# A change to a kernel

A Trainium2 kernel in raw Bass. Each change is traced through the code before it is run; then its result is given, and at the end why.

## The inputs

From the reference program:

~~~python
D_MODEL = 1024
BATCH = 1
SEQ = 256
DEPTH = 1
CHUNK = 64
N_META = 16
Q_BLOCK = 128
N_PAD = Q_BLOCK - N_META
PREFIX = N_PAD + N_META
MIX_WIDTH = D_MODEL
RET_HEADS = 4
RET_DV = (MIX_WIDTH // 2) // RET_HEADS
RET_DK = RET_DV // 2
FOX_HEADS = 8
FOX_DH = (MIX_WIDTH // 2) // FOX_HEADS
D_FF = 2816
CONV_W = 3
ROPE_BASE = 10000.0
EPS = 1e-6
NEG = -1e30
RET_QK = RET_HEADS * RET_DK
RET_V = RET_HEADS * RET_DV
FOX_W = FOX_HEADS * FOX_DH
SPLIT_POINTS = (RET_QK, 2 * RET_QK, 2 * RET_QK + RET_V, 2 * RET_QK + 2 * RET_V,
                2 * RET_QK + 2 * RET_V + FOX_W, 2 * RET_QK + 2 * RET_V + 2 * FOX_W,
                2 * RET_QK + 2 * RET_V + 3 * FOX_W)
IN_WIDTH = 2 * RET_QK + 2 * RET_V + 3 * FOX_W + FOX_HEADS
DEPTH_2 = 2
SB_HEADS = 8
SB_HEAD_DIM = 64
SB_WIDTH = SB_HEADS * SB_HEAD_DIM
CONV_CH = D_MODEL // 2
CONV_K = 31
NORM_EPS = 1e-6
LN_EPS = 1e-5
IN_SIZES = [SB_WIDTH, SB_WIDTH, SB_WIDTH, CONV_CH, CONV_CH, D_MODEL, D_MODEL]
def setup_inputs(seed=0):
    out = dict(first_inputs(seed))
    for name, value in second_inputs(seed + 1).items():
        if name != "x":
            out[name + "_2"] = value
    return out
def setup_inputs(seed=0):
    import zlib
    import numpy as np
    out = dict(_drawn_inputs(seed))
    spreads = {}
    factors = {'ret_norm_g': 5.411,
     'ffn_norm_g': 3.419,
     'conv_b': 5.02,
     'conv_b_2': 3.576,
     'conv_ln_b_2': 6.626}
    for name, (base, spread) in spreads.items():
        noise = np.random.default_rng([zlib.crc32(name.encode()), seed]).standard_normal(out[name].shape)
        drawn = base * np.exp(spread * noise) if base else spread * noise
        out[name] = __import__('jax').numpy.asarray(drawn.astype(out[name].dtype))
    for name, factor in factors.items():
        out[name] = (out[name] * factor).astype(out[name].dtype)
    return out
~~~

## The kernel

This version passes the check below. Parts that the changes do not touch are left out, as marked.

~~~python
from collections import namedtuple
from contextlib import ExitStack
import numpy as np
import concourse.bass as bass
from concourse import mybir
F32 = mybir.dt.float32
F32R = mybir.dt.float32r
ALU = mybir.AluOpType
ACT = mybir.ActivationFunctionType
P = 128
D = 1024
DC = D // P
SEQ, META = 256, 16
T = META + SEQ
FF = 2816
FC = FF // P
LAYERS = 2
RET_H, RET_DK, RET_DV, CHUNK = 4, 64, 128, 64
FOX_H, FOX_DH = 8, 64
SB_H, SB_DH = 8, 64
CONV_W, CONV_K = 3, 31
CC = 4
T_A, T_B = META - CONV_W + 1, META
HALF_D = D // 2
G_FIRST_LAST = 3 + 3 * LAYERS
LAST_SLABS, LAST_HALF = FC, FC // 2
# ... lines 27 to 57 left out
BLK = [(0, 128), (128, 256), (256, 272)]
SB_AT = [16, 288, 0]
SBW, SB_SEG = 432, 144
FOX_A, FOX_B, FOX_W = slice(0, P), slice(P, 3 * P), 3 * P
FOX_MASK = FOX_W + T
FOX_LO = slice(32, 32 + FOX_H)
RET_FROM = [0, 80, 208]
RET_AT = [0, 272, 464]
RETW = 528
# ... lines 67 to 76 left out
PRM_G = 0
PRM_RETG = 80
PRM_WFF = PRM_RETG + RET_H
PRM_CW1 = PRM_WFF + DC * FOX_H
PRM_CB1 = PRM_CW1 + FC * CONV_W
PRM_CW2 = PRM_CB1 + FC
PRM_CB2 = PRM_CW2 + LAYERS * CC * CONV_K
PRM_LNG = PRM_CB2 + LAYERS * CC
PRM_LNB = PRM_LNG + LAYERS * CC
# ... lines 86 to 94 stand in the diff
SC1["ff"] = (SC1["decay"][0], T)
SC1["fe"] = (SC1["decay"][0] + T, T)
SC1["fm"] = (SC1["decay"][0] + 2 * T, T)
SC1_CONST = SC1["prob"][0]
# ... lines 99 to 143 left out
FORGET, TURN_V = 2, 5
FOX_AT = [6, 8, 10, 12, 14]
FOX_PAIRS, TAIL = 4, 4
# ... lines 147 to 152 stand in the diff
def build(nc, hT, meta2, w8, w11, fbias, prm_d, cst1_d, cst_d, gain_d, out_d):
    ctx = ExitStack()
    with ctx:
        def sb(name, shape, dt=F32):
            return ctx.enter_context(nc.sbuf_tensor(name, shape, dt))
        def sem(name):
            return ctx.enter_context(nc.semaphore(name))
# ... lines 160 to 169 left out
        proj = sb("proj", [P, 24, T])
# ... lines 171 to 183 left out
        rinv = sb("rinv", [P, T])
        gmix = sb("gmix", [P, 2 * DC])
        ones = cst[:, 0:P]
        ident = cst[:, P:2 * P]
        signs = proj[:, RG:RG + 4, :].rearrange("p c t -> p (c t)")[:, 0:2 * P + SBW]
        minus_later, minus_ones, hide = signs[:, 0:P], signs[:, P:2 * P], signs[:, 2 * P:]
        def s1(name):
            a, n = SC1[name]
            return scr[:, a:a + n]
# ... lines 193 to 199 stand in the diff
        prob, probT, decay_a = (s1(x).rearrange("p (b n) -> p b n", b=2) for x in ("prob", "probT", "decay"))
        prob_tail = s1("prob")[:, 0:T]
        qz = s1("qz").rearrange("p (c n) -> p c n", c=CC)
        decay_b = proj[:, RET_DECAY:RET_DECAY + 4, :].rearrange("p c t -> p (c t)")[:, 0:2 * RETW].rearrange("p (b n) -> p b n", b=2)
        decays = [decay_a, decay_b]
        vT2 = [s1("prob")[:, 0:3 * P], s1("prob")[:, 3 * P:], s1("qz")[:, 0:3 * P], s1("lf")]
# ... lines 206 to 213 stand in the diff
        keep, attn = (s2(x).rearrange("p (b n) -> p b n", b=2) for x in ("keep", "attn"))
        keep_hi, keep_lo = (ax[:, k, SPARE_KEEP:SPARE_KEEP + 4, :].rearrange("p c t -> p (c t)")[:, 0:2 * SBW]
                            .rearrange("p (b n) -> p b n", b=2) for k in range(2))
# ... lines 217 to 220 left out
        flat = proj[:, :, :].rearrange("p c t -> p (c t)")
# ... lines 222 to 227 left out
        W = [ctx.enter_context(nc.psum_tensor(f"W{i}", [P, 512], F32)) for i in range(4)]
        XP = ctx.enter_context(nc.psum_tensor("XP", [P, 2, 512], F32))
        XQ = ctx.enter_context(nc.psum_tensor("XQ", [P, 2, 512], F32))
        X = [XP[:, 0, :], XP[:, 1, :], XQ[:, 0, :], XQ[:, 1, :]]
        fox_out = XQ[:, :, FOX_W:]
        tail_out = XQ[:, 1, FOX_W:].rearrange("p (c h q) -> p c h q", c=CC, h=2)
        raw_landed = [sem(f"raw_landed{j}") for j in range(4)]
        hi_ready = [sem(f"hi_ready{j}") for j in range(4)]
        lo_ready = [sem(f"lo_ready{j}") for j in range(4)]
        mm_done = sem("mm_done")
        evac_done = sem("evac_done")
        xh_ready, xl_ready = sem("xh_ready"), sem("xl_ready")
        sq_ready, acc_done = sem("sq_ready"), sem("acc_done")
        acc_zero = sem("acc_zero")
        stat_mm, sqrt_ready, r_ready = (sem(x) for x in ("stat_mm", "sqrt_ready", "r_ready"))
        conv_ready, act_ready = sem("conv_ready"), sem("act_ready")
        prod_ready = sem("prod_ready")
        ah_ready, al_ready = sem("ah_ready"), sem("al_ready")
        cv_first, cv_step = sem("cv_first"), sem("cv_step")
        zero_set, warm_set, rest_zero = sem("zero_set"), sem("warm_set"), sem("rest_zero")
        half_landed = sem("half_landed")
        hi_first, lo_first = sem("hi_first"), sem("lo_first")
        h_landed = [sem(f"h_landed{i}") for i in range(DC // 2)]
# ... lines 251 to 264 stand in the diff
                             "rsqrt_ready", "rn_step", "rg_ready", "ro_ready", "ro_hi", "ro_lo"))
        gain_step, gain_ready = sem("gain_step"), sem("gain_ready")
        fin_zero, fin_sq, fin_add, fin_mm, fin_sqrt, fin_ready, fin_h = (
            sem(x) for x in ("fin_zero", "fin_sq", "fin_add", "fin_mm", "fin_sqrt", "fin_ready", "fin_h"))
        meta_sq, meta_sum, meta_h, meta_hi, meta_lo = (
            sem(x) for x in ("meta_sq", "meta_sum", "meta_h", "meta_hi", "meta_lo"))
        wo_half, minus_ready = sem("wo_half"), sem("minus_ready")
        ln_high, ln_low = sem("ln_high"), sem("ln_low")
        sum_hi, sum_lo = sem("sum_hi"), sem("sum_lo")
        glu_sig, u_ready, conv_step = (sem(x) for x in ("glu_sig", "u_ready", "conv_step"))
        v2_mm, v2_ready = sem("v2_mm"), sem("v2_ready")
        z_mm, soft_step, keep_ready, cum_mm, attn_ready, o_mm, o_hi, o_lo, hide_ready, tap_first, keep_high, keep_low = (
            sem(x) for x in ("z_mm", "soft_step", "keep_ready", "cum_mm", "attn_ready", "o_mm", "o_hi", "o_lo",
                             "hide_ready", "tap_first", "keep_high", "keep_low"))
        ln_step, ln_sum, ln_mm, ln_cent, ln_sq, ln_sqrt, ln_rcp, ln_norm, ln_silu, s_hi, s_lo = (
            sem(x) for x in ("ln_step", "ln_sum", "ln_mm", "ln_cent", "ln_sq", "ln_sqrt", "ln_rcp", "ln_norm",
                             "ln_silu", "s_hi", "s_lo"))
        sig_ready, mix_ready, mix_hi, mix_lo = (
            sem(x) for x in ("sig_ready", "mix_ready", "mix_hi", "mix_lo"))
        h_turned, h_moved = sem("h_turned"), sem("h_moved")
        tok_mm, tok_res, tok_sq, pre_ready, tok_gain, tok_root, tok_ready, out_vector, out_scalar, out_sent = (
            sem(x) for x in ("tok_mm", "tok_res", "tok_sq", "pre_ready", "tok_gain", "tok_root", "tok_ready", "out_vector",
# ... lines 287 to 289 left out
            return DC * p
        def first_square(m):
            return (X[0], X[1], W[3])[m % 3][:, 0:T]
# ... lines 293 to 299 stand in the diff
            at = (0, 0, 3 * P, T)[hd]
            return X[hd][0:T - 2 * P, at:at + 64]
        POOL_ALL, SHARED, POOL_NONE = (0, 1, 2, 3), (0, 2), ()
# ... lines 303 to 308 left out
        UP1, WO1, DOWN1 = x_places(T_A, T_B), a_places(T_A), (d_places(T_B), SHARED)
# ... lines 310 to 404 left out
        def _(pool):
            def lo(g, j, place):
                pool.wait_ge(hi_ready[j], g + 1)
                pool.tensor_tensor(low(j, place), packed(j, place), high(j, place).bitcast(F32),
                                   ALU.subtract).then_inc(lo_ready[j], 1)
# ... lines 410 to 415 left out
                for j in SHARED:
                    lo(g, j, UP[0][j])
            def slab_lo(s):
# ... lines 419 to 424 stand in the diff
            pool.wait_ge(gate_step, 1)
            pool.tensor_tensor(wffr[:, 1, :], wff, wffr[:, 0, :].bitcast(F32), ALU.subtract).then_inc(gate_step, 1)
            for s in range(2, 6):
                slab_lo(s)
            pool.wait_ge(ff_step, 2)
            slab_lo(6)
            pool.wait_ge(cst_landed, 32)
            pool.tensor_copy(identr[:, :], ident).then_inc(hide_ready, 1)
            pool.tensor_copy(hider[:, :], hide).then_inc(hide_ready, 1)
            pool.tensor_copy(later_r[:, :], minus_later).then_inc(hide_ready, 1)
            pool.tensor_copy(selr[:, :], ident[0:P, 0:FOX_H]).then_inc(gate_step, 1)
            pool.wait_ge(gate_step, 3)
            pool.tensor_copy(selr[FOX_LO, :], ident[FOX_LO, FOX_LO]).then_inc(gate_step, 1)
            pool.wait_ge(gate_step, 4)
            pool.tensor_copy(tailr[:, :].rearrange("p (h q) -> p h q", h=FOX_H),
                             selr[:, :].bitcast(F32).rearrange("p (h q) -> p h q", q=1).to_broadcast(
                                 [P, FOX_H, T - 2 * P])).then_inc(mask_ready, 1)
            pool.memset(qz[:, :, :], 0.0).then_inc(qz_zero, 1)
            pool.memset(proj[:, FQ:FK + 2 * CC - 1, 0:T_A], 0.0).then_inc(q_zero, 1)
# ... lines 444 to 476 left out
        def _(act):
# ... lines 478 to 485 left out
            def sqrt_stat(p, t=0, fin=False):
                act.wait_ge(stat_mm, p + 1)
                act.activation(rinv[:, t:], X[3][:, t:T], ACT.Sqrt, scale=-1.0 / D if p > 1 else 1.0 / D,
                               bias=eps[:, 1:2] if fin else eps[:, 0:1]).then_inc(sqrt_ready, 1)
# ... lines 490 to 494 left out
            def split_x(p, m, t=0):
                act.activation(xh[:, bass.ds(m, 1), t:], h[:, bass.ds(m, 1), t:], ACT.Copy,
                               scale=prm[:, bass.ds(PRM_G + 8 * p + m, 1)]).then_inc(xh_ready, 1)
            def square(p, m, b, t=0):
                act.activation(sq[:, b, t:], h[:, bass.ds(m, 1), t:], ACT.Square).then_inc(sq_ready, 1)
            def ffn_up(g, f, p, own, nxt, conv=False, t=0, fin=False):
                ta = T_A if conv else t
                def group(i, own, nxt, first=False):
                    for j in range(4):
# ... lines 504 to 508 left out
                        if j % 2 == 0 and conv:
                            act.wait_ge(evac_done, 4 * (g + i) + j + 1)
                            act.activation(actv[:, b, t:], gate[:, b, t:T], ACT.Identity,
                                           scale=prm[:, bass.ds(PRM_CW1 + CONV_W * c, 1)],
                                           bias=prm[:, bass.ds(PRM_CB1 + c, 1)]).then_inc(cv_first, 1)
# ... lines 514 to 528 left out
                if fin:
                    act.wait_ge(fin_mm, 1)
                    act.activation(fin_r[:, T_B:], X[2][:, T_B:T], ACT.Sqrt, scale=1.0 / D,
                                   bias=eps[:, 0:1]).then_inc(fin_sqrt, 1)
# ... lines 533 to 542 left out
            def two_norms_tail(p, m, b, n):
                act.wait_ge(acc_done, DC * p + m - 1)
                act.wait_ge(evac_done, n)
                act.activation(sq[:, b, T_B:], h[:, bass.ds(m, 1), T_B:], ACT.Square,
                               scale=gmix[:, bass.ds(DC + m, 1)]).then_inc(sq_ready, 1)
# ... lines 548 to 550 left out
                act.activation(xh[:, bass.ds(m, 1), T_B:], h[:, bass.ds(m, 1), T_B:], ACT.Copy,
                               scale=gmix[:, bass.ds(m, 1)]).then_inc(xh_ready, 1)
            def meta_split(p):
                act.wait_ge(mm_done, 4 * G_DN1)
                act.wait_ge(m2_landed, 16)
                for m in range(DC):
                    act.activation(xh[:, m, 0:META], m2[:, m, :], ACT.Copy,
                                   scale=prm[:, PRM_G + DC * p + m:PRM_G + DC * p + m + 1]).then_inc(meta_hi, 1)
# ... lines 559 to 626 left out
            act.wait_ge(mm_done, 1)
# ... lines 628 to 633 left out
            def values_on_tokens(b, bank):
                act.wait_ge(vt_mm, b + 1)
                act.wait_ge(rest_zero, 1)
                r = BLK[b][1] - BLK[b][0]
                act.activation(vT[0:r, b, :], X[bank][0:r, :], ACT.Copy).then_inc(vt_ready, 1)
            def tail_query(c):
                act.wait_ge(evac_done, FQ + 2 * c + 1)
                act.wait_ge(qz_zero, 1)
                for half in range(2):
                    p0, q0, w = 64 * half, 2 * (T - 2 * P) * c + (T - 2 * P) * half, T - 2 * P
# ... lines 644 to 658 stand in the diff
                    act.activation(probT[:, 0, :], X[2][:, 0:FOX_W], ACT.Copy).then_inc(ft_ready, 1)
                else:
                    act.activation(probT, XQ[:, :, 0:FOX_W], ACT.Copy).then_inc(ft_ready, 1)
            def fox_hi(i):
                act.wait_ge(fo_mm, i + 1)
                if i == TAIL:
                    for half in range(2):
                        p0 = 64 * half
                        act.activation(ah[p0:p0 + 64, CC:DC, 2 * P:T], tail_out[p0:p0 + 64, :, half, :],
                                       ACT.Copy).then_inc(fo_hi, 1)
                else:
                    act.activation(ah[:, CC + i, 0:2 * P].rearrange("p (b n) -> p b n", b=2), fox_out,
                                   ACT.Copy).then_inc(fo_hi, 1)
            def ret_decay(hd):
# ... lines 673 to 679 stand in the diff
                act.wait_ge(rt_mm, hd + 1)
                if hd == 0:
                    act.wait_ge(rs_ready, 3)
                act.activation(vT2[hd], X[2][:, 0:3 * P], ACT.Copy).then_inc(rt_ready, 1)
            def ret_square(hd):
                act.wait_ge(ro_mm, hd + 1)
                act.activation(proj[:, RET_O + hd, :], X[3][:, 0:T], ACT.Copy).then_inc(ro_copy, 1)
                act.activation(proj[:, RET_SQ + hd, :], X[3][:, 0:T], ACT.Square).then_inc(ro_sq, 1)
            def ret_sqrt(hd):
                act.wait_ge(rv_mm, hd + 1)
                act.activation(X[hd % 2][:, 0:T], X[hd % 2][:, 0:T], ACT.Sqrt, scale=1.0 / RET_DV,
                               bias=eps[:, 0:1]).then_inc(rsqrt_ready, 1)
            for s in range(4 * N_QKV1):
# ... lines 693 to 707 left out
                if s == 3:
                    act.wait_ge(ff_step, 1)
                    act.wait_ge(fb_landed, 16)
                    act.activation(fe_s, ff_s, ACT.Abs, bias=fb_s).then_inc(ff_log, 1)
                    act.wait_ge(ff_log, 1)
                    act.activation(fe_s, fe_s, ACT.Exp, scale=-1.0).then_inc(ff_log, 1)
                    act.wait_ge(ff_log, 2)
                    act.activation(X[3][0:FOX_H, 0:T], fe_s, ACT.Ln, bias=1.0).then_inc(ff_log, 1)
                if s - 1 in FOX_AT:
# ... lines 717 to 724 stand in the diff
                if s == RET_S + 1:
                    act.preload_act_table_set("sqrt_and_others")
                if RET_V < s <= RET_V + RET_H:
                    ret_square(s - RET_V - 1)
                if s == RET_V + RET_H - 1:
                    fox_hi(TAIL)
# ... lines 731 to 736 left out
            act.wait_ge(evac_done, 4 * N_QKV1)
            act.wait_ge(rn_step, 6)
            for hd in range(RET_H):
                if hd == RET_H - 1:
                    act.wait_ge(rn_step, 8)
                act.activation(ret_silu(hd), proj[:, RG + hd, T_A:], ACT.Silu).then_inc(rg_ready, 1)
# ... lines 743 to 751 left out
            def mixer(g, l, p, t):
                def first_tap(c):
                    act.wait_ge(u_ready, CC * l + c + 1)
                    act.activation(y[:, c, t:], u[:, c, t:T], ACT.Identity,
                                   scale=prm[:, PRM_CW2 + CC * CONV_K * l + CONV_K * c:PRM_CW2 + CC * CONV_K * l + CONV_K * c + 1],
                                   bias=prm[:, PRM_CB2 + CC * l + c:PRM_CB2 + CC * l + c + 1]).then_inc(tap_first, 1)
# ... lines 758 to 838 left out
                for c in range(CC):
                    act.wait_ge(ln_norm, CC * l + c + 1)
                    act.activation(y[:, c, t:], y[:, c, t:], ACT.Silu, scale=prm[:, PRM_LNG + CC * l + c:PRM_LNG + CC * l + c + 1],
                                   bias=prm[:, PRM_LNB + CC * l + c:PRM_LNB + CC * l + c + 1]).then_inc(ln_silu, 1)
# ... lines 843 to 872 left out
            def token_root(b):
# ... lines 874 to 876 left out
                act.activation(tok_rec[:, b:b + 1], tok_sum[:, k:k + 1], ACT.Sqrt, scale=1.0 / D,
                               bias=tok_pre[:, 2 * b:2 * b + 1]).then_inc(tok_root, 1)
            def token_scale(b):
                act.wait_ge(tok_ready, b + 1)
                act.wait_ge(tok_gain, b + 1)
                act.activation(scaled_t[:, b, 0:CC, :], htok[:, 0:CC, b, :], ACT.Copy,
                               scale=tok_rec[:, b:b + 1]).then_inc(out_scalar, 1)
# ... lines 884 to 902 left out
        def _(dve):
# ... lines 904 to 915 left out
            def scaled(out, bank, n, t=0):
                dve.wait_ge(mm_done, n)
                return dve.tensor_tensor(out, W[bank][:, t:T], rinv[:, t:], ALU.mult)
# ... lines 919 to 1020 left out
            def gains():
                last, first = (prm[:, PRM_G + DC * k:PRM_G + DC * k + DC] for k in (G_FIRST_LAST, 2))
# ... lines 1023 to 1071 left out
            def first_out_proj(g, p, t):
                def add(m):
# ... lines 1074 to 1113 left out
            def lo_part(j, half):
# ... lines 1115 to 1119 left out
                dve.tensor_tensor(low(j, place, a, e), packed(j, place, a, e), high(j, place, a, e).bitcast(F32),
                                  ALU.subtract).then_inc(lo_ready[j] if half else lo_first, 1)
            dve.wait_ge(prm_landed, 16)
            dve.tensor_tensor(wffg[:, :, :], wff_s[:, :, :],
                              prm[:, PRM_G:PRM_G + DC].rearrange("p (k n) -> p k n", n=1).to_broadcast([P, DC, FOX_H]),
                              ALU.mult).then_inc(wffg_ready, 1)
# ... lines 1126 to 1131 left out
                dve.wait_ge(h_landed[m // 2], 16)
                take_lo(0, m)
            lo_part(1, 0)
# ... lines 1135 to 1142 stand in the diff
                dve.wait_ge(ff_step, 1)
                dve.wait_ge(fb_landed, 16)
                dve.tensor_scalar(fm_s, ff_s, fb_s, 0.0, ALU.add, ALU.min).then_inc(ff_step, 1)
# ... lines 1146 to 1183 stand in the diff
                dve.wait_ge(fp_step, i + 1)
                if i == TAIL:
                    dve.tensor_scalar(prob_tail, X[0][:, 0:T], rsinv[:, 0, 0:1], None, ALU.mult).then_inc(fp_ready, 1)
                    return
                for b, cols in enumerate((FOX_A, FOX_B)):
                    w = P * (b + 1)
                    dve.tensor_tensor(prob[:, :, cols], XP[:, :, cols], rsinv[:, :, b:b + 1].to_broadcast([P, 2, w]),
                                      ALU.mult).then_inc(fp_ready, 1)
            def fox_lo(i):
                if i == TAIL:
                    for half in range(2):
                        p0 = 64 * half
                        dve.wait_ge(fo_hi, FOX_PAIRS + half + 1)
                        dve.tensor_tensor(al[p0:p0 + 64, CC:DC, 2 * P:T], tail_out[p0:p0 + 64, :, half, :],
                                          ah[p0:p0 + 64, CC:DC, 2 * P:T].bitcast(F32), ALU.subtract).then_inc(fo_lo, 1)
                    return
                dve.wait_ge(fo_hi, i + 1)
                dve.tensor_tensor(al[:, CC + i, 0:2 * P].rearrange("p (b n) -> p b n", b=2), fox_out,
                                  ah[:, CC + i, 0:2 * P].bitcast(F32).rearrange("p (b n) -> p b n", b=2),
                                  ALU.subtract).then_inc(fo_lo, 1)
# ... lines 1204 to 1207 left out
            def rotary(k, s, dst):
                t = first_token(s)
                a, part = W[s % 4][:, t:T], proj[:, s, t:]
# ... lines 1211 to 1215 left out
                if s % 2:
# ... lines 1217 to 1220 left out
                    dve.tensor_tensor(proj[:, dst + 1, t:], a, proj[:, s - 1, t:], ALU.add).then_inc(evac_done, 2)
# ... lines 1222 to 1227 left out
            def ret_last_weights():
                dve.wait_ge(rs_mm, 2)
                for hd in (2, 0, 1, 3):
                    d = decays[hd // 2][0:T - 2 * P, hd % 2, RET_AT[2]:RETW]
                    dve.scalar_tensor_tensor(d, ret_last(hd), RET_DK ** -0.5, d, ALU.mult, ALU.mult).then_inc(rs_ready, 1)
            def ret_norm(hd):
# ... lines 1234 to 1236 left out
                dve.scalar_tensor_tensor(proj[:, RET_O + hd, :], proj[:, RET_O + hd, :], prm[:, PRM_RETG + hd:PRM_RETG + hd + 1],
                                         X[hd % 2][:, 0:T], ALU.mult, ALU.mult).then_inc(rn_step, 1)
            for s in range(4 * N_QKV1):
# ... lines 1240 to 1254 stand in the diff
                    fox_max(FOX_AT.index(s - 1))
                if s == RET_S + 1:
                    ret_weights(0)
# ... lines 1258 to 1262 left out
                if RQ <= s < RV:
                    rotary((s - RQ) // 2, s, ROTQ if s < RK else ROTK)
                else:
                    if s == FQ:
                        dve.wait_ge(q_zero, 1)
# ... lines 1268 to 1274 stand in the diff
                    forget_logs()
            ret_norm(RET_H - 1)
            def ret_gate(hd):
                dve.wait_ge(rn_step, 2 * hd + 2)
                dve.wait_ge(rg_ready, hd + 1)
                dve.tensor_tensor(proj[:, RET_O + hd, T_A:], proj[:, RET_O + hd, T_A:], ret_silu(hd),
                                  ALU.mult).then_inc(ro_ready, 1)
            def ret_lo(hd):
                dve.wait_ge(ro_hi, hd + 1)
                dve.tensor_tensor(al[:, hd, :], proj[:, RET_O + hd, :], ah[:, hd, :].bitcast(F32),
                                  ALU.subtract).then_inc(ro_lo, 1)
# ... lines 1286 to 1435 left out
            def token_residual(b, first, n):
                bank = X[0] if first % CC else W[2 * b + first // CC]
                part = bank[:, 0:P * n].rearrange("p (m n) -> p m n", n=P)
# ... lines 1439 to 1482 left out
        def _(pe):
# ... lines 1484 to 1486 left out
            def slab(g, j, rhs, out, at=0, start=True, stop=True, each=None):
                places, low_first, pairs = rhs
                pe.wait_ge(lo_ready[j], g + 1)
                for k, (mh, ml) in enumerate(pairs):
# ... lines 1491 to 1493 left out
                    first, last = start and k == 0, stop and k == len(pairs) - 1
# ... lines 1495 to 1566 left out
            def last_down(g, f):
                def products(n, b, half, a=0, e=HALF_D):
                    out = X[0][:, 0:e - a] if a else W[2 * b + half][:, 0:e]
                    for k in range(2):
# ... lines 1571 to 1573 left out
                        first, last = n % LAST_HALF == 0 and k == 0, n % LAST_HALF == LAST_HALF - 1 and k == 1
# ... lines 1575 to 1616 left out
            def mm(out, lhsT, rhs, start):
                return pe.matmul(out, lhsT, rhs, start=start, stop=True, skip_group_check=True)
# ... lines 1619 to 1630 left out
            def first_slab():
# ... lines 1632 to 1650 left out
                ins.then_inc(mm_done, 1)
                gates.then_inc(ff_mm, 1)
            def second_slab():
                for half in range(2):
# ... lines 1655 to 1658 left out
                    for k in range(half * DC // 2, (half + 1) * DC // 2):
                        wh, wl = weights(1, first_x(1)[1], k)
                        pe.matmul(W[1][:, 0:T], wh, xh[:, k, :], start=k == 0, stop=False, skip_group_check=True)
# ... lines 1662 to 1683 stand in the diff
                    pe.wait_ge(fp_ready, 2 * c)
                pe.wait_ge(evac_done, FK + 2 * c + 1)
                q, k = proj[:, FQ + 2 * c, :], proj[:, FK + 2 * c, :]
                for half in range(2):
                    sel = selr[:, 2 * c + half:2 * c + half + 1].to_broadcast([P, P])
                    own = X[half][:, 0:FOX_W].rearrange("p (s n) -> p s n", n=P)[:, 0:3:2, :]
                    masks = fmaskr[:, 0:FOX_W].rearrange("p (s n) -> p s n", n=P)[:, 0:3:2, :]
                    mm(own, identr[:, :], masks, True)
                    mm(X[half][:, 0:FOX_W], sel, csums, False)
                for b, cols in enumerate((FOX_A, FOX_B)):
                    for half in range(2):
                        p = slice(64 * half, 64 * half + 64)
                        ins = mm(X[half][:, cols], q[p, P * b:P * b + P], k[p, 0:P * (b + 1)], False)
                ins.then_inc(fl_mm, 1)
# ... lines 1698 to 1704 stand in the diff
                for c in range(CC):
                    rows = slice(32 * c, 32 * c + 32)
# ... lines 1707 to 1727 stand in the diff
                for b in range(2):
                    for half in range(2):
                        p0 = 64 * half
                        ins = mm(X[3][p0:p0 + 64, FOX_W:], vT[:, b, P * c + p0:P * c + p0 + 64],
                                 probT[:, half, P * (b + 1):P * (b + 2)], b == 0)
                ins.then_inc(fo_mm, 1)
            def tail_values(c):
# ... lines 1735 to 1738 left out
                for b in range(3):
                    for half in range(2):
                        p0, q0, q1 = 64 * half, w * c + w // 2 * half, w * c + w // 2 * (half + 1)
                        ins = mm(X[3][p0:p0 + 64, FOX_W + q0:FOX_W + q1], vT[:, b, P * c + p0:P * c + p0 + 64],
                                 probT[:, 0, P * b + q0:P * b + q1], b == 0)
                if c == CC - 1:
# ... lines 1745 to 1750 stand in the diff
                    ins.then_inc(vt_mm, 1)
            def ret_turn(hd):
                pe.wait_ge(evac_done, RV + hd + 1)
# ... lines 1754 to 1758 left out
                for b, (a, e) in enumerate(BLK):
                    ins = pe.transpose(X[2][0:e - a, P * b:P * b + P], proj[:, RV + hd, a:e], ident)
# ... lines 1761 to 1780 left out
            def ret_values(hd):
# ... lines 1782 to 1785 left out
                if hd == RET_H - 1:
                    pe.wait_ge(fo_lo, FOX_PAIRS + 2)
# ... lines 1788 to 1791 left out
            def ret_sums(hd):
# ... lines 1793 to 1795 left out
                mm(X[hd % 2][:, 0:T], ones, proj[:, RET_SQ + hd, :], True).then_inc(rv_mm, 1)
            pe.wait_ge(warm_set, 1)
            keep_warm(WARM_UP)
            for s in range(4 * N_QKV1):
# ... lines 1800 to 1802 left out
                    second_slab()
                else:
                    project(s // 4, s % 4, x_rhs(first_token(s)), t=first_token(s))
# ... lines 1806 to 1826 stand in the diff
                    ret_values(s - RET_V)
                if RET_T <= s < RET_T + RET_H:
# ... lines 1829 to 1835 left out
            fox, ret = a_rhs(T_A, *range(CC, DC)), a_rhs(T_A, *range(CC))
            fox_ret = a_rhs(T_A, *range(CC, DC), *range(CC))
            pe.wait_ge(fo_lo, FOX_PAIRS + 2)
            for c in range(4):
                emptied(4 * G_WO1 + c - 3)
                ins = slab(G_WO1, c // 2, fox, W[c][:, T_A:T], at=CC * (c % 2), stop=False)
                if c % 2:
                    ins.then_inc(mm_done, 1)
# ... lines 1844 to 1851 left out
            def mixer(g, l, t):
# ... lines 1853 to 1869 left out
                def sums(c):
# ... lines 1871 to 1881 left out
                    for bank in range(2):
                        both = X[bank][:, mid:SBW].rearrange("p (s n) -> p s n", n=SB_SEG)[:, :, P:SB_SEG]
# ... lines 1884 to 1961 left out
def down_slabs(w):
    rows = w.reshape(FC, P, D)
# ... lines 1964 to 1967 left out
def branch_slabs(w):
    cols = chunk_cols(0, DC)
    return [np.concatenate([tiles(w, cols[2 * j]), tiles(w, cols[2 * j + 1])], 1) for j in range(4)]
def chunked(v):
    return np.asarray(v).reshape(-1, P).T
def constants():
    i = np.arange(P)
    ident = np.eye(P)
    later_than = (i[:, None] >= i[None, :])
    unseen = np.ones((P, SBW))
    for b, (a, e) in enumerate(BLK):
# ... lines 1979 to 1985 stand in the diff
    dist = np.full((P, RETW), 1e5)
    for b, (a, e) in enumerate(BLK):
        s, t = a + i[:, None], np.arange(RET_FROM[b], T)[None, :]
        seen = ((s + PAD) // CHUNK <= (t + PAD) // CHUNK) & (s < T)
        dist[:, RET_AT[b]:RET_AT[b] + T - RET_FROM[b]] = np.where(seen, np.abs(t - s), 1e5)
    half = RET_DK // 2
# ... lines 1992 to 1998 stand in the diff
    from concourse.bass_utils import run_bass_kernel_spmd
    a = {k: np.asarray(v) for k, v in inputs.items()}
    w_in = a["w_in"][0]
    at = np.cumsum([0, 256, 256, 512, 512, 512, 512, 512])
    order = chunk_cols(at[6], CC) + interleaved(chunk_cols(at[4], CC), chunk_cols(at[5], CC)) + half_heads(at[0]) + half_heads(at[1]) + chunk_cols(at[2], 8)
    s8 = [tiles(w_in, c) for c in order]
    w_out = np.roll(a["w_out"][0], D // 2, axis=0)
    cols = chunk_cols(0, DC)
    for rows in (w_out[:D // 2], w_out[D // 2:]):
        s8 += [np.concatenate([tiles(rows, cols[2 * j]), tiles(rows, cols[2 * j + 1])], 1) for j in range(2)]
# ... lines 2009 to 2011 left out
    for l in range(LAYERS):
        for f in ("ffn1", "ffn2"):
            up = [tiles(w, c) for c in chunk_cols(0, FC) for w in (a[f + "_w_gate_2"][l], a[f + "_w_up_2"][l])]
            if f == "ffn2":
                w = a["w_in_2"][l]
                cols = (interleaved(chunk_cols(1536, 4), chunk_cols(2048, 4)) + chunk_cols(1024, 4)
# ... lines 2018 to 2036 left out
    first, every = constants()
    arrays = {
# ... lines 2039 to 2046 left out
        "gain": np.tile(a["final_norm_2"].reshape(1, DC, P), (P, 1, 1)),
# ... lines 2048 to 2057 left out
~~~

## The check

Each version is built for the chip and then run in the instruction-level simulator with its race detector on. The run must end, and the outputs must be finite and agree with the reference within bounds. A version can fail by a data race, a semaphore race, a deadlock, NaN or inf, wrong values, a read of memory that it has not written, or a refusal by the build. The simulator fills memory that was never written with NaN and refuses most reads of bytes that still belong to an earlier tile.

## Change 1, to the kernel above

~~~diff
--- before.py
+++ after.py
@@ -86,9 +86,9 @@
 PRM_N = PRM_LNB + LAYERS * CC
 o = 0
 SC1 = {}
-for name, n in [("later", T), ("mask", FOX_MASK), ("dist", RETW), ("cos", T), ("sin", T), ("prob", 2 * FOX_W),
+for name, n in [("mask", FOX_MASK), ("dist", RETW), ("cos", T), ("sin", T), ("prob", 2 * FOX_W),
                 ("probT", 2 * FOX_W), ("decay", 2 * RETW), ("qz", CC * P), ("wffg", DC * FOX_H),
-                ("fbias", 1), ("lf", 3 * P), ("mx", 6), ("nmx", 4), ("rsum", 4), ("rinv", 4)]:
+                ("fbias", 1), ("lf", 3 * P), ("nmx", 4), ("rsum", 4), ("rinv", 4)]:
     SC1[name] = (o, n)
     o += n
 SC1_N = o
@@ -147,6 +147,7 @@
 RET_S, RET_T, RET_V, RET_SUM = 17, 18, 19, 20
 WARM_UP = 3
 FV, FQ, FK, RQ, RK, RV, RG = 0, 4, 5, 12, 14, 16, 20
+FOX_QUERIES = range(FQ, FK + 2 * CC - 1, 2)
 ROTQ, ROTK, RET_O, RET_DECAY, RET_SQ = 0, 2, 12, 4, 8
 SPARE_SUM, SPARE_MASK, SPARE_KEEP = 8, 9, 16
 VV, QQ, GSB, GCV = 0, 4, 8, 16
@@ -193,7 +194,7 @@
         def s2(name):
             a, n = SC2[name]
             return scr[:, a:a + n]
-        later, fmask, dist, cos, sin = (s1(x) for x in ("later", "mask", "dist", "cos", "sin"))
+        fmask, dist, cos, sin = (s1(x) for x in ("mask", "dist", "cos", "sin"))
         spare = ax[:, 0, SPARE_MASK:SPARE_MASK + 4, :].rearrange("p c t -> p (c t)")
         fmaskr, csums = spare[:, 0:FOX_MASK], spare[:, FOX_MASK:FOX_MASK + FOX_W]
         csumr = ah[0:P, SPARE_SUM, :]
@@ -206,8 +207,7 @@
         wffg = s1("wffg").rearrange("p (k n) -> p k n", k=DC)
         wff_s = prm[:, PRM_WFF:PRM_WFF + DC * FOX_H].rearrange("p (k n) -> p k n", k=DC)
         ff_s, fe_s, fm_s, fb_s = (s1(x)[0:FOX_H, :] for x in ("ff", "fe", "fm", "fbias"))
-        lf_s = s1("lf").rearrange("p (b r n) -> p b r n", b=3, r=P // FOX_H)
-        mx, nmx, rsum, rsinv = (s1(x).rearrange("p (b n) -> p b n", b=2) for x in ("mx", "nmx", "rsum", "rinv"))
+        nmx, rsum, rsinv = (s1(x).rearrange("p (b n) -> p b n", b=2) for x in ("nmx", "rsum", "rinv"))
         kpad = s2("kpad").rearrange("p (c n) -> p c n", c=CC)
         u = s2("u").rearrange("p (c n) -> p c n", c=CC)
         y = s2("y").rearrange("p (c n) -> p c n", c=CC)
@@ -251,14 +251,14 @@
         prm_landed, late_landed, cst_landed, c1_landed, m2_landed = (
             sem(x) for x in ("prm_landed", "late_landed", "cst_landed", "c1_landed", "m2_landed"))
         fb_landed, q_zero, eps_set = sem("fb_landed"), sem("q_zero"), sem("eps_set")
-        wffg_ready, ff_mm, ff_step, ff_log, lt_mm, lf_ready, c_mm, c_ready = (
-            sem(x) for x in ("wffg_ready", "ff_mm", "ff_step", "ff_log", "lt_mm", "lf_ready", "c_mm", "c_ready"))
+        wffg_ready, ff_mm, ff_step, ff_log, csum_zero, c_ready = (
+            sem(x) for x in ("wffg_ready", "ff_mm", "ff_step", "ff_log", "csum_zero", "c_ready"))
         vt_mm, vt_ready, rt_mm, rt_ready = (sem(x) for x in ("vt_mm", "vt_ready", "rt_mm", "rt_ready"))
         mask_ready, gate_step, qz_zero, qz_ready, lf_zero = (
             sem(x) for x in ("mask_ready", "gate_step", "qz_zero", "qz_ready", "lf_zero"))
-        fl_mm, fl_max, fl_exp, fp_step, fp_ready, ft_mm, ft_ready, fo_mm, fo_hi, fo_lo, fl_step = (
+        fl_mm, fl_max, fl_exp, fp_step, fp_ready, ft_mm, ft_ready, fo_mm, fo_hi, fo_lo = (
             sem(x) for x in ("fl_mm", "fl_max", "fl_exp", "fp_step", "fp_ready", "ft_mm", "ft_ready", "fo_mm",
-                             "fo_hi", "fo_lo", "fl_step"))
+                             "fo_hi", "fo_lo"))
         rot_scale, rot_step, rot_ready = sem("rot_scale"), sem("rot_step"), sem("rot_ready")
         rs_mm, rd_ready, rs_ready, ro_mm, ro_copy, ro_sq, rv_mm, rsqrt_ready, rn_step, rg_ready, ro_ready, ro_hi, ro_lo = (
             sem(x) for x in ("rs_mm", "rd_ready", "rs_ready", "ro_mm", "ro_copy", "ro_sq", "rv_mm",
@@ -293,7 +293,7 @@
         def gated(b, conv, t):
             return prod[:, b, t:] if conv else W[2 * b + 1][:, t:T]
         def first_token(s):
-            return T_A if s in range(FQ, FK + 2 * CC - 1, 2) or RQ <= s < RK or s >= RG else 0
+            return T_A if s in FOX_QUERIES or RQ <= s < RK or s >= RG else 0
         def ret_silu(hd):
             return (XQ[:, 0, T_A:T], XQ[:, 1, T_A:T], XP[:, 0, T_A:T], XP[:, 1, T_A:T])[hd]
         def ret_last(hd):
@@ -419,6 +419,8 @@
                 lo(s // 4, s % 4, first_x(s)[s % 4])
             for k, value in enumerate((EPS, EPS * EPS, LN_EPS)):
                 pool.memset(eps[:, k:k + 1], value).then_inc(eps_set, 1)
+            pool.memset(csums.bitcast(F32), 0.0).then_inc(csum_zero, 1)
+            pool.memset(csumr.bitcast(F32), 0.0).then_inc(csum_zero, 1)
             wff = prm[:, PRM_WFF:PRM_WFF + DC * FOX_H]
             pool.wait_ge(prm_landed, 16)
             pool.tensor_copy(wffr[:, 0, :], wff).then_inc(gate_step, 1)
@@ -644,15 +646,16 @@
                     act.activation(qz[p0:p0 + 64, c, q0:q0 + w], proj[p0:p0 + 64, FQ + 2 * c, 2 * P:T],
                                    ACT.Copy).then_inc(qz_ready, 1)
             def fox_exp(i):
-                act.wait_ge(fl_max, i + 1)
                 if i == TAIL:
-                    act.activation(X[0][:, 0:T], X[0][:, 0:T], ACT.Exp, bias=nmx[:, 0, 0:1], scale=FOX_DH ** -0.5,
+                    act.wait_ge(fl_max, 2 * FOX_PAIRS + 1)
+                    act.activation(X[0][:, 0:T], X[0][:, 0:T], ACT.Exp, bias=nmx[:, 0, 0:1],
                                    accum_out=rsum[:, 0, 0:1]).then_inc(fl_exp, 1)
                     return
+                act.wait_ge(fl_max, 2 * i + 2)
                 for half in range(2):
                     for b, cols in enumerate((FOX_A, FOX_B)):
                         act.activation(XP[:, half, cols], XP[:, half, cols], ACT.Exp, bias=nmx[:, half, b:b + 1],
-                                       scale=FOX_DH ** -0.5, accum_out=rsum[:, half, b:b + 1]).then_inc(fl_exp, 1)
+                                       accum_out=rsum[:, half, b:b + 1]).then_inc(fl_exp, 1)
             def fox_probT(i):
                 act.wait_ge(ft_mm, i + 1)
                 if i == TAIL:
@@ -673,7 +676,7 @@
                 if hd == 0:
                     act.wait_ge(c1_landed, 16)
                 elif hd == 2:
-                    act.wait_ge(fl_max, FOX_PAIRS + 1)
+                    act.wait_ge(fl_max, 2 * FOX_PAIRS + 1)
                 act.activation(decays[hd // 2][:, hd % 2, :], dist, ACT.Exp,
                                scale=float(np.log1p(-2.0 ** (-5.0 - hd)))).then_inc(rd_ready, 1)
             def ret_vT(hd):
@@ -717,8 +720,8 @@
                     fox_exp(FOX_AT.index(s - 1))
                 if s in FOX_AT[:FOX_PAIRS]:
                     tail_query(FOX_AT.index(s))
-                if s - 4 in FOX_AT[:FOX_PAIRS]:
-                    fox_hi(FOX_AT.index(s - 4))
+                if s - 5 in FOX_AT[:FOX_PAIRS]:
+                    fox_hi(FOX_AT.index(s - 5))
                 if s in (RET_S - 1, RET_S):
                     for k in range(2):
                         ret_decay(2 * (s - RET_S + 1) + k)
@@ -1135,8 +1138,6 @@
             lo_part(1, 1)
             for m in range(DC):
                 add_square(0, m, m % 2, first=m == 0)
-            def rows(b):
-                return BLK[b][1] - BLK[b][0]
             def forget_gates():
                 dve.wait_ge(ff_mm, 1)
                 dve.tensor_tensor(ff_s, X[2][0:FOX_H, 0:T], rinv[0:FOX_H, :], ALU.mult).then_inc(ff_step, 1)
@@ -1146,38 +1147,31 @@
             def forget_logs():
                 dve.wait_ge(ff_log, 3)
                 dve.wait_ge(ff_step, 2)
-                dve.tensor_tensor(ff_s, fm_s, X[3][0:FOX_H, 0:T], ALU.subtract).then_inc(ff_step, 1)
-            def forget_tokens():
-                dve.wait_ge(lt_mm, 1)
+                dve.tensor_tensor(X[3][0:FOX_H, 0:T], fm_s, X[3][0:FOX_H, 0:T], ALU.subtract).then_inc(ff_step, 1)
+                dve.wait_ge(ff_step, 3)
                 dve.wait_ge(lf_zero, 1)
-                for b in range(3):
-                    both = X[2][0:rows(b), FOX_H * b:FOX_H * b + FOX_H].rearrange("p (r n) -> p r n", r=1)
-                    dve.tensor_scalar(lf_s[0:rows(b), b, 0:5:4, :], both.to_broadcast([rows(b), 2, FOX_H]),
-                                      -1.0 / FOX_DH ** -0.5, None, ALU.mult).then_inc(lf_ready, 1)
+                dve.tensor_tensor_scan(X[2][0:FOX_H, 0:T], X[3][0:FOX_H, 0:T], s1("lf")[0:FOX_H, 0:T], 0.0, ALU.subtract,
+                                       ALU.add).then_inc(ff_step, 1)
             def forget_parts():
-                dve.wait_ge(c_mm, 1)
-                for b, cols in enumerate((FOX_A, FOX_B)):
-                    dve.tensor_copy(csums[:, cols], X[2][0:P, 0:P * (b + 1)]).then_inc(c_ready, 1)
-                dve.wait_ge(c_ready, 2)
-                for b, cols in enumerate((FOX_A, FOX_B)):
-                    dve.tensor_tensor(csums[FOX_LO, cols], X[2][FOX_LO, 0:P * (b + 1)], csums[FOX_LO, cols].bitcast(F32),
+                dve.wait_ge(ff_step, 4)
+                dve.wait_ge(csum_zero, 2)
+                parts = (csums[:, FOX_A], csums[:, FOX_B], csumr)
+                widths = (P, 2 * P, T)
+                for part, w in zip(parts, widths):
+                    dve.tensor_copy(part[0:FOX_H, :], X[2][0:FOX_H, 0:w]).then_inc(c_ready, 1)
+                dve.wait_ge(c_ready, 3)
+                for part, w in zip(parts, widths):
+                    dve.tensor_tensor(part[FOX_LO, :], X[2][0:FOX_H, 0:w], part[0:FOX_H, :].bitcast(F32),
                                       ALU.subtract).then_inc(c_ready, 1)
-                dve.tensor_copy(csumr, X[2][0:P, 0:T]).then_inc(c_ready, 1)
-                dve.wait_ge(c_ready, 5)
-                dve.tensor_tensor(csumr[FOX_LO, :], X[2][FOX_LO, 0:T], csumr[FOX_LO, :].bitcast(F32),
-                                  ALU.subtract).then_inc(c_ready, 1)
             def fox_max(i):
                 dve.wait_ge(fl_mm, i + 1)
                 if i == TAIL:
-                    dve.tensor_reduce(mx[:, 0, 0:1], X[0][:, 0:T], mybir.AxisListType.X, ALU.max).then_inc(fl_step, 1)
-                    dve.wait_ge(fl_step, 2 * i + 1)
-                    dve.tensor_scalar(nmx[:, 0, 0:1], mx[:, 0, 0:1], -FOX_DH ** -0.5, None, ALU.mult).then_inc(fl_max, 1)
+                    dve.tensor_reduce(nmx[:, 0, 0:1], X[0][:, 0:T], mybir.AxisListType.X, ALU.max,
+                                      negate=True).then_inc(fl_max, 1)
                     return
                 for b, cols in enumerate((FOX_A, FOX_B)):
-                    dve.tensor_reduce(mx[:, :, b:b + 1], XP[:, :, cols].rearrange("p h (k n) -> p h k n", k=1),
-                                      mybir.AxisListType.X, ALU.max).then_inc(fl_step, 1)
-                dve.wait_ge(fl_step, 2 * i + 2)
-                dve.tensor_scalar(nmx, mx[:, :, 0:2], -FOX_DH ** -0.5, None, ALU.mult).then_inc(fl_max, 1)
+                    dve.tensor_reduce(nmx[:, :, b:b + 1], XP[:, :, cols].rearrange("p h (k n) -> p h k n", k=1),
+                                      mybir.AxisListType.X, ALU.max, negate=True).then_inc(fl_max, 1)
             def fox_probs(i):
                 dve.wait_ge(fl_exp, 4 * i + (1 if i == TAIL else 4))
                 dve.reciprocal(rsinv, rsum).then_inc(fp_step, 1)
@@ -1240,15 +1234,14 @@
                 if s == 0:
                     norm_factor(0)
                     dve.wait_ge(r_ready, 1)
+                if s == TURN_V - 1:
+                    forget_parts()
                 if s == TURN_V:
-                    forget_tokens()
                     rotary_scales()
-                if s == TURN_V + 1:
-                    forget_parts()
                 if s - 2 in FOX_AT:
                     fox_probs(FOX_AT.index(s - 2))
-                if s - 4 in FOX_AT[:FOX_PAIRS]:
-                    fox_lo(FOX_AT.index(s - 4))
+                if s - 5 in FOX_AT[:FOX_PAIRS]:
+                    fox_lo(FOX_AT.index(s - 5))
                 if s == RET_V + RET_H - 1:
                     fox_lo(TAIL)
                 if s - 1 in FOX_AT:
@@ -1268,7 +1261,12 @@
                     if s == RG:
                         dve.wait_ge(minus_ready, 1)
                     t = first_token(s)
-                    scaled(proj[:, s, t:], s % 4, s + 1, t).then_inc(evac_done, 1)
+                    if s in FOX_QUERIES:
+                        dve.wait_ge(mm_done, s + 1)
+                        dve.scalar_tensor_tensor(proj[:, s, t:], W[s % 4][:, t:T], FOX_DH ** -0.5, rinv[:, t:], ALU.mult,
+                                                 ALU.mult).then_inc(evac_done, 1)
+                    else:
+                        scaled(proj[:, s, t:], s % 4, s + 1, t).then_inc(evac_done, 1)
                 if s == 2:
                     forget_gates()
                 if s == 3:
@@ -1662,22 +1660,10 @@
                         pe.matmul(W[1][:, 0:T], wh, xl[:, k, :], start=False, stop=False, skip_group_check=True)
                         ins = pe.matmul(W[1][:, 0:T], wl, xh[:, k, :], start=False, stop=k == DC - 1, skip_group_check=True)
                 ins.then_inc(mm_done, 1)
-            def forget_turn():
-                pe.wait_ge(ff_step, 3)
-                for b, (a, e) in enumerate(BLK):
-                    ins = mm(X[2][0:e - a, FOX_H * b:FOX_H * b + FOX_H], ff_s[:, a:e], ident[0:FOX_H, 0:FOX_H], b == 0)
-                ins.then_inc(lt_mm, 1)
-            def forget_sums():
-                pe.wait_ge(lf_ready, 3)
-                pe.wait_ge(c1_landed, 16)
-                for b, (a, e) in enumerate(BLK):
-                    ins = mm(X[2][0:P, a:T], lf_s[:, b, :, :].rearrange("p r n -> p (r n)"),
-                             later[:, 0:T - a], b == 0)
-                ins.then_inc(c_mm, 1)
             def fox_logits(c):
                 if c == 0:
                     pe.wait_ge(vt_ready, 3)
-                    pe.wait_ge(c_ready, 4)
+                    pe.wait_ge(c_ready, 6)
                     pe.wait_ge(hide_ready, 3)
                     pe.wait_ge(mask_ready, 2)
                 else:
@@ -1698,7 +1684,6 @@
             def tail_logits():
                 pe.wait_ge(fp_ready, 2 * FOX_PAIRS)
                 pe.wait_ge(qz_ready, 2 * CC)
-                pe.wait_ge(c_ready, 6)
                 out = X[0][:, 0:T]
                 mm(out, identr[:, :], fmaskr[:, FOX_W:], True)
                 mm(out, tailr[:, :], csumr, False)
@@ -1707,21 +1692,20 @@
                     ins = mm(out[rows, :], qz[:, c, rows], proj[:, FK + 2 * c, :], False)
                 ins.then_inc(fl_mm, 1)
             def fox_turn(i):
-                if i:
-                    pe.wait_ge(fo_lo, i)
                 pe.wait_ge(fp_ready, 2 * i + 2)
                 for half in range(2):
                     for k in range(3):
                         ins = pe.transpose(X[2 + half][:, P * k:P * k + P], prob[:, half, P * k:P * k + P], ident)
                 ins.then_inc(ft_mm, 1)
             def tail_turn():
-                pe.wait_ge(fo_lo, FOX_PAIRS)
                 pe.wait_ge(fp_ready, 2 * FOX_PAIRS + 1)
                 for b, (a, e) in enumerate(BLK):
                     ins = pe.transpose(X[2][0:e - a, P * b:P * b + P], prob_tail[:, a:e], ident)
                 ins.then_inc(ft_mm, 1)
             def fox_values(c):
                 pe.wait_ge(ft_ready, c + 1)
+                if c:
+                    pe.wait_ge(fo_lo, c)
                 for half in range(2):
                     p0 = 64 * half
                     mm(X[2][p0:p0 + 64, FOX_W:], vT[:, 0, P * c + p0:P * c + p0 + 64], probT[:, half, 0:P], True)
@@ -1745,6 +1729,7 @@
                     ins.then_inc(fo_mm, 1)
             def fox_turn_v():
                 pe.wait_ge(evac_done, FV + CC)
+                pe.wait_ge(ff_step, 4)
                 for b, bank in enumerate((0, 1, 3)):
                     for c in range(CC):
                         ins = turn(X[bank], c, proj[:, FV + c, :], b)
@@ -1806,21 +1791,18 @@
                 if s == FORGET:
                     pe.wait_ge(cst_landed, 32)
                     stat(0)
-                if s == TURN_V - 1:
-                    forget_turn()
                 if s == TURN_V:
-                    forget_sums()
                     fox_turn_v()
                 if s in FOX_AT[:FOX_PAIRS]:
                     fox_logits(FOX_AT.index(s))
                 if s == FOX_AT[TAIL]:
                     tail_logits()
+                if s - 4 in FOX_AT[:FOX_PAIRS]:
+                    fox_values(FOX_AT.index(s - 4))
                 if s - 2 in FOX_AT[:FOX_PAIRS]:
                     fox_turn(FOX_AT.index(s - 2))
                 if s == FOX_AT[TAIL] + 2:
                     tail_turn()
-                if s - 3 in FOX_AT[:FOX_PAIRS]:
-                    fox_values(FOX_AT.index(s - 3))
                 if RET_T <= s < RET_T + CC:
                     tail_values(s - RET_T)
                 if RET_V <= s < RET_V + RET_H:
@@ -1979,7 +1961,6 @@
         key, query = P * b + i[:, None], np.arange(P * b, T)[None, :]
         unseen[:, SB_AT[b]:SB_AT[b] + T - P * b] = ~((key < query) & (key < T))
     every = np.concatenate([np.ones((P, P)), ident, -1.0 * later_than, -np.ones((P, P)), NEG * unseen], 1)
-    later = (i[:, None] <= np.arange(T)[None, :])
     keys, rows = np.arange(T)[None, :], np.concatenate([i, i + P, 2 * P + i % (T - 2 * P)])
     mask = np.concatenate([np.where(keys[:, 0:w] <= rows[P * b:P * b + P, None], 0.0, HIDDEN)
                            for b, w in enumerate((P, 2 * P, T))], 1)
@@ -1992,7 +1973,7 @@
     inv = 1.0 / (np.float32(10000.0) ** (np.arange(half, dtype=np.float32) / np.float32(half)))
     ang = (np.arange(T, dtype=np.float32)[None, :] + np.float32(PAD)) * inv.astype(np.float32)[:, None]
     ang = np.tile(ang, (RET_H, 1)).astype(np.float32)
-    first = np.concatenate([later, mask, dist, np.cos(ang), np.sin(ang)], 1)
+    first = np.concatenate([mask, dist, np.cos(ang), np.sin(ang)], 1)
     return first.astype(np.float32), every.astype(np.float32)
 def kernel(**inputs):
     import concourse.bacc as bacc
~~~

### Trace

**Step 1. Hunks in order.**
- SC1: drops `later` (T = 272 columns) and `mx` (6). Later offsets shift.
- Adds `FOX_QUERIES = range(4, 12, 2)`, which is slots 4, 6, 8, 10.
- Views: `later`, `lf_s` and `mx` go.
- Semaphores: `lt_mm`, `lf_ready`, `c_mm` and `fl_step` go; `csum_zero` arrives.
- `first_token` uses the new name.
- Pool: memsets `csums` and `csumr`, `csum_zero` +2.
- ACT: `fox_exp` loses its scale, and its `fl_max` waits become 2i+2 and 9. `ret_decay(2)` waits for 9. `fox_hi` moves from s-4 to s-5.
- DVE: `forget_logs` writes X[3] in place, then scans into X[2]. `forget_parts` reads X[2][0:8] at s = 4. `fox_max` reduces into `nmx` with `negate=True`. `fox_lo` moves to s-5. Queries are scaled at evacuation.
- PE: the turn and sum matmuls go. `fox_logits(0)` waits `c_ready` 6. `fox_turn` and `tail_turn` lose their `fo_lo` waits, `fox_values` gains one and moves to s-4 ahead of the turn, and `fox_turn_v` waits `ff_step` 4.
- Host: `later` leaves `first`.

**Step 2. Does the constant layout still agree?** `first` is mask, dist, cos, sin. SC1 starts with the same four, and `SC1_CONST = SC1["prob"][0]` is the sum of their widths. The views ff, fe, fm take 3·272 = 816 of the 1056 decay columns. `lf` has 384 columns, and the scan reads 272. `nmx` with 4 columns gives [P, 2, 2]. The layout agrees.

**Step 3. Is the scan legal and ordered?** `forget_gates` brings `ff_step` to 2, the subtract to 3, and the scan waits for 3 and makes 4. Data0 is X[3] in PSUM and data1 is `lf` in SBUF, so there is one PSUM tensor input; the Trainium skill's PSUM page warns only of two. Output X[2] is fp32. The gate read of X[2] precedes it through `ff_step` 1. `lf` is awaited with `lf_zero`; its memset is left out. The old 128-wide stationary operand needed zeros in it, and the new read lies inside those rows and columns.

With state minus data0, the result is minus the running sum of log forget. The old factor -1/scale followed by Exp's scale gives the same. Which side of `ALU.subtract` takes the state is not printed, and the Trainium skill does not say. This stays a risk to the values, without a line that decides it.

**Step 4. Are all 128 rows of `csums` and `csumr` written before PE reads them?** The memsets cover all partitions. DVE waits `csum_zero` 2, then copies rows 0:8 (`c_ready` 3), waits for 3, and writes rows 32:40 as X[2][0:8] minus the high part (`c_ready` 6). `selr` picks identity rows 0:8 and 32:40, matching. Columns reach 656 + 384 = 1040 of 1152. `fox_logits(0)` waits for 6; `tail_logits` follows on the same PE queue. The subtract's output starts in another quadrant than its inputs; the VectorE page names no refusal for that. Covered.

**Step 5. Are X[2] and X[3] free at the next PE write?** `fox_turn_v` at s = 5 writes banks 0, 1, 3; `ff_step` 4 puts it after the scan has read X[3]. X[2] is next written at s = 8, behind `c_ready` 6. This holds.

**Step 6. Scaling and maxima.** Slots 4, 6, 8, 10 are multiplied by 0.125 once, under `mm_done` s+1. `tail_query` copies the scaled values. Logits become q·k/8 minus the cumulative sum, so Exp needs no scale. `fl_max` counts two for each of four pairs, 8, and 9 with the tail: `fox_exp(0)` waits 2, `fox_exp(3)` waits 8, the tail waits 9, `ret_decay(2)` waits 9. `nmx` is rewritten only after `fl_mm` i+2, behind `fp_ready` 2(i+1) and hence behind the Exps. The counts match.

**Step 7. Pipeline order, first and middle trips.** PE at s = 8 runs turn(0). At s = 10 it runs logits(2), values(0), turn(1). At s = 12 it runs values(1), which waits `fo_lo` 1, then turn(2). Turn(1) writes columns 0:384 of X[2] and X[3], while `fox_hi(0)` and `fox_lo(0)` read columns 384:512 of the same banks. The old wait in `fox_turn` separated them. The PSUM page counts disjoint columns in one bank as a collision.

Now only ACT's own order can separate them: `fox_probT(1)` needs `ft_mm` 2, and if ACT issues it before `fox_hi(0)` at s = 11, the reads follow turn(1). The call of `fox_probT` is left out. If it comes at s-2, it is at s = 10 and the pairs are ordered. `probT` itself is safe, since values(i) precedes turn(i+1) on PE.

**Step 8. Last trip.** PE at s = 16: values(3) waits `fo_lo` 3 and writes `fox_out`. `tail_turn` then waits only `fp_ready` 9. ACT reads pair 3 in `fox_hi(3)` at s = 17, and DVE in `fox_lo(3)` at s = 17, raising `fo_lo` to 4. PE at s = 18 runs `tail_values(0)`, which writes `X[3][..., FOX_W + q0:FOX_W + q1]`, columns 384 on: the very bytes that `fox_lo(3)` reads.

The removed `pe.wait_ge(fo_lo, FOX_PAIRS)` was the printed order. What replaces it? `ft_ready` 5 comes from `fox_probT(TAIL)`, which under s-2 is ACT work at s = 16, before `fox_hi(3)`. The next printed PE wait on `fo_lo` is in `ret_values(3)`, value 6, at s = 22. `project` at s = 18 reuses W[2], last filled at s = 14, so its reuse requires no more than evacuation 15; `fox_lo(3)` comes after evacuation 17 on DVE. Neither orders the pair.

If `fox_probT` comes after `fox_hi` at s-3 instead, this edge improves for ACT, but step 7's bank conflict opens. The opening lines of `tail_values` are left out; a wait there could still close it.

**Step 9. Could the old wait have caused the removal?** `fox_hi(3)` is behind `fox_probT(TAIL)` under s-2, which needs `tail_turn`; keeping the wait would have been a cycle. So the removal avoids a deadlock, yet the need moves to `tail_values`, and no hunk adds it there. The ret matmuls that fill `ret_last(2)`, in X[2] from column 384, may also have lost that cover; their lines are left out.

**Step 10. Weighing.** No deadlock is visible: `fox_values(c)` waits `fo_lo` c, produced at s = 9+2c, before its PE place at s = 10+2c. Values hang on the scan's subtract order alone. The strongest finding is the last pair: PE overwrites X[3] from column 384 with no printed wait after ACT's and DVE's reads. The forecast is a data race on that bank, with doubt because of the unprinted waits.

Verdict before the run: it fails with a data race (chance of passing: 45 in 100).

### Result

The version deadlocked.

~~~text
DeadlockException: Deadlock detected!
simulate(): machine quiescent with 33 timeline(s) still parked — deadlock:
  core 0 I-1110: parked on SemWait { wait: SyncWait { sync_type: semaphore, id: 107, ant_name: Some("hi_ready3"), wait_mode: sem_ge_imm, wait_value: Some(4), wait_reg: None }, receive_overhead_ns: 35 }
  core 0 I-116: parked on SemWait { wait: SyncWait { sync_type: semaphore, id: 107, ant_name: Some("hi_ready3"), wait_mode: sem_ge_reg, wait_value: None, wait_reg: Some("SP_tmp_84") }, receive_overhead_ns: 0 }
  core 0 I-1477: parked on SemWait { wait: SyncWait { sync_type: semaphore, id: 163, ant_name: Some("fl_max"), wait_mode: sem_ge_imm, wait_value: Some(6), wait_reg: None }, receive_overhead_ns: 8 }
[cut]
~~~

## Trying a fix

The message parks one instruction on `fl_max` at 6. That is `fox_exp(2)`, whose wait is 2i+2, at s = 11 on ACT. `fox_max(2)` raises `fl_max` to 6, also at s = 11. The change moved both `fox_hi` and `fox_lo` to s-5, so pair 0 falls in the same trip. DVE calls `fox_lo(0)` before `fox_max(2)`, and it waits for `fo_hi` 1. ACT calls `fox_hi(0)` only after `fox_exp(2)`. Each engine waits for the other's later work. The `hi_ready3` wait at 4 is likely a consequence. The same cycle stands at s = 13 and 15. A repair must let the maximum precede the DVE wait; reordering DVE keeps ACT as written. Steps 8 and 9 also found no printed `fo_lo` 4 cover, so PE waits for it at s = 17.

~~~diff
--- before.py
+++ after.py
@@ -1241,10 +1241,10 @@
                 if s - 2 in FOX_AT:
                     fox_probs(FOX_AT.index(s - 2))
-                if s - 5 in FOX_AT[:FOX_PAIRS]:
-                    fox_lo(FOX_AT.index(s - 5))
                 if s == RET_V + RET_H - 1:
                     fox_lo(TAIL)
                 if s - 1 in FOX_AT:
                     fox_max(FOX_AT.index(s - 1))
+                if s - 5 in FOX_AT[:FOX_PAIRS]:
+                    fox_lo(FOX_AT.index(s - 5))
                 if s == RET_S + 1:
                     ret_weights(0)
@@ -1804,4 +1804,6 @@
                 if s == FOX_AT[TAIL] + 2:
                     tail_turn()
+                if s == RET_S:
+                    pe.wait_ge(fo_lo, FOX_PAIRS)
                 if RET_T <= s < RET_T + CC:
                     tail_values(s - RET_T)
~~~

At s = 11, 13 and 15 `fox_max` now needs only the logits of the trip before, so `fox_exp`, `fox_hi` and `fox_lo` can follow. The new PE wait at s = 17 needs `values(3)` from s = 16, which precedes it, and orders pair 3's reads before `tail_values`. Risks are the unprinted place of `fox_probT`, which decides whether turn(i+1) and `fox_hi(i)` are ordered, and the scan's subtract order. A pass is more likely than not. Chance of passing: 71 in 100.

The patched version gave wrong values.

~~~text
output 0 (1, 256, 1024): relative error 1.756e-01 (under 2e-2 is asked for); farthest at (0, 79, 142): -0.6319941282272339 for -1.5947000980377197
~~~

### A second try, on top of the first

The run ended without a race or deadlock, so the first fault is gone. Wrong values that it hid now show: relative error 1.756e-01 on output 0. Step 3 had left one value risk, the operand order of the scan's `ALU.subtract`. `forget_logs` puts g, the log forget value, in X[3] and passes it as data0. If the operation is state minus g, X[2] is the negative running sum. If it is g minus state, the sums run g1, g2-g1, g3-g2+g1: the sign alternates and no cumulative sum forms. The result stays finite but wrong, so the second order is the likely one. The zeros from `lf` change neither. A repair that does not depend on operand order: store -g by swapping the operands of the tensor subtract, then scan with `ALU.add` twice. This gives the sum `csums` needs.

~~~diff
--- before.py
+++ after.py
@@ -1148,8 +1148,8 @@
                 dve.wait_ge(ff_log, 3)
                 dve.wait_ge(ff_step, 2)
-                dve.tensor_tensor(X[3][0:FOX_H, 0:T], fm_s, X[3][0:FOX_H, 0:T], ALU.subtract).then_inc(ff_step, 1)
+                dve.tensor_tensor(X[3][0:FOX_H, 0:T], X[3][0:FOX_H, 0:T], fm_s, ALU.subtract).then_inc(ff_step, 1)
                 dve.wait_ge(ff_step, 3)
                 dve.wait_ge(lf_zero, 1)
-                dve.tensor_tensor_scan(X[2][0:FOX_H, 0:T], X[3][0:FOX_H, 0:T], s1("lf")[0:FOX_H, 0:T], 0.0, ALU.subtract,
+                dve.tensor_tensor_scan(X[2][0:FOX_H, 0:T], X[3][0:FOX_H, 0:T], s1("lf")[0:FOX_H, 0:T], 0.0, ALU.add,
                                        ALU.add).then_inc(ff_step, 1)
             def forget_parts():
~~~

Addition gives the same sum whichever side holds the state, and the swapped subtract supplies the sign the logits need: minus the cumulative log forget. Semaphore counts, widths and banks stay the same, so no new race or wait arises. The remaining risk is that another line of the change, such as the query scale or the negated maximum, also bends the values; those agree on recount. A pass is likely. Chance of passing: 86 in 100.

The patched version passed the check.

The pass bears out the second cause: additions that do not depend on operand order give the right values, with the scan and its semaphore counts kept. The patch cures both faults. It was not run on a chip. The first try said that a repair must let the maximum precede the DVE wait; that is too strict, since calling `fox_hi` before `fox_exp` on ACT would break the cycle as well. No run tested the wait for `fo_lo` 4 at `s == RET_S` alone, so neither its need nor its cover for left-out lines is proven.

## Why change 1 failed

The rule for the deadlock comes from the code and a skill page. A semaphore wait needs its increment, and the Trainium skill's PSUM page calls the ScalarE and VectorE queues strict FIFO. A call that stands behind a blocked wait on its own engine therefore cannot supply the partner's count. Before the change, `s - 4` put `fox_hi` and `fox_lo` in even trips, while `fox_exp` and `fox_max` stood in odd ones. A chip would hang too.

The rule for the values is that subtraction in a recurrence depends on which side holds the state. State minus data0 accumulates; data0 minus state alternates. The two runs of patched versions differ only in the operand order of the tensor subtract and in the scan's first operation. Under the first reading both would give the same sums, so they bear out the second. Before the change, matmuls with `later` formed the sum and the factor `-1.0 / FOX_DH ** -0.5` gave its sign, so no operand order mattered. This fault raises no error and leaves finite, wrong numbers.

The trace in hindsight. Step 10 is false in "No deadlock is visible". It compared only `fox_values(c)` with the trip that raises `fo_lo`, and never set the ACT and DVE orders of one trip side by side. Step 6 counted `fl_max` rightly but closed on "The counts match" without asking what DVE must pass before `fox_max(2)`. Step 7 even placed `fox_hi(0)` at `s` = 11. All four calls of that trip are printed. Steps 7 and 8 followed PE on to `fox_values(1)` at `s` = 12 and to later calls, which cannot complete because `fo_lo` never reaches 1.

Step 3 deserved more weight: it named the operand order of `ALU.subtract` as an open risk to the values, and step 10 repeated it, but the forecast went to the race. The second run showed that the risk was real.

The race of step 8, from the removed `pe.wait_ge(fo_lo, FOX_PAIRS)`, was never reached without a printed wait in its place: the first run had none printed, but stopped before PE came to `tail_values(0)`. The patched version has one at `s == RET_S`, so the runs do not decide whether unprinted lines already closed it.

To carry over. When a software-pipelined call moves by one trip on two in-order engines, write out each engine's order within the new trip and check every wait against calls that now stand before its producer on the other engine. Matching semaphore totals do not show this. When a scan replaces a matmul sum, expand its first three terms under each operand order, or choose an operation for which the order does not matter.
